# A change to a kernel

A Trainium2 kernel in raw Bass. Each change is traced through the code before it is run; then its result is given, and at the end why.

## The inputs

From the reference program:

~~~python
D_MODEL = 1024
BATCH = 1
SEQ = 512
DEPTH = 1
CHUNK = 64
Q_BLOCK = 128
N_MEM = 256
MIX_WIDTH = D_MODEL
FOX_WIDTH = MIX_WIDTH // 2
HGRN_WIDTH = MIX_WIDTH - FOX_WIDTH
FOX_HEAD_DIM = 64
FOX_HEADS = FOX_WIDTH // FOX_HEAD_DIM
HGRN_KEY_DIM = 128
HGRN_HEADS = HGRN_WIDTH // HGRN_KEY_DIM
HGRN_VAL_DIM = HGRN_WIDTH // HGRN_HEADS
X_HEADS = 4
X_HEAD_DIM = D_MODEL // X_HEADS
D_FF = 4 * D_MODEL
EPS = 1e-6
SPLITS = (FOX_WIDTH, FOX_WIDTH, FOX_WIDTH, FOX_HEADS, HGRN_WIDTH, HGRN_WIDTH, HGRN_WIDTH, HGRN_WIDTH)
IN_COLS = sum(SPLITS)
DEPTH_2 = 2
GRID_W = 64
POOL_WINDOWS = (2, 4, 8, 16)
N_POOL_GROUPS = 4
POOL_GROUP_DIM = D_MODEL // 8
POOL_DIM = N_POOL_GROUPS * POOL_GROUP_DIM
ATT_HEADS = 8
ATT_KV_HEADS = 2
ATT_HEAD_DIM = D_MODEL // 16
ATT_Q_DIM = ATT_HEADS * ATT_HEAD_DIM
ATT_KV_DIM = ATT_KV_HEADS * ATT_HEAD_DIM
ROPE_THETA = 10000.0
EVEN_IN_DIM = POOL_DIM + ATT_Q_DIM + 2 * ATT_KV_DIM
EVEN_MIX_DIM = POOL_DIM + ATT_Q_DIM
MLSTM_HEADS = 8
CONV_K = 5
def setup_inputs(seed=0):
    out = dict(first_inputs(seed))
    for name, value in second_inputs(seed + 1).items():
        if name != "x":
            out[name + "_2"] = value
    return out
def setup_inputs(seed=0):
    import zlib
    import numpy as np
    out = dict(_drawn_inputs(seed))
    spreads = {}
    factors = {'norm_mix_g': 3.332,
     'hgrn_lb_logits': 8.0,
     'hgrn_norm_g': 6.187,
     'norm_x_g': 8.0,
     'norm_mem_g': 8.0,
     'norm_ff_g': 2.985,
     'ev_b_pool_2': 6.106,
     'ev_q_gain_2': 8.0,
     'ev_k_gain_2': 8.0,
     'od_conv_b_2': 25.502}
    for name, (base, spread) in spreads.items():
        noise = np.random.default_rng([zlib.crc32(name.encode()), seed]).standard_normal(out[name].shape)
        drawn = base * np.exp(spread * noise) if base else spread * noise
        out[name] = __import__('jax').numpy.asarray(drawn.astype(out[name].dtype))
    for name, factor in factors.items():
        out[name] = (out[name] * factor).astype(out[name].dtype)
    return out
~~~

## The kernel

This version passes the check below. Parts that the changes do not touch are left out, as marked.

~~~python
from contextlib import ExitStack
import numpy as np
import concourse.bass as bass
from concourse import mybir
F32 = mybir.dt.float32
F32R = mybir.dt.float32r
BF16 = mybir.dt.bfloat16
U32 = mybir.dt.uint32
ALU = mybir.AluOpType
ACT = mybir.ActivationFunctionType
AX = mybir.AxisListType.X
P = 128
D = 1024
S = 512
# ... lines 15 to 32 left out
V_MIX, V_X, V_MEM, V_FF, V_FINAL, V_LB, V_HG, V_C, V_BPOOL, V_SPOOL, V_CW, V_CB, V_QG, V_KG = (
    0, 8, 16, 24, 32, 40, 48, 49, 57, 61, 65, 105, 113, 114)
V_ROWS = 115
def plan():
    units = []
    def add(w, k0, kc, c0, cols, blocks=2):
        units.append((w, k0, kc, c0, cols, blocks))
# ... lines 40 to 84 left out
        for g0 in range(0, FF2, D):
            for c0 in range(g0, min(g0 + D, FF2), UC):
                add(f"ffn_w1_2.{layer}", 0, KC, c0, UC)
                add(f"ffn_w3_2.{layer}", 0, KC, c0, UC)
            for c0 in range(0, D, UC):
                add(f"ffn_w2_2.{layer}", g0 // P, min(g0 + D, FF2) // P - g0 // P, c0, UC)
    stage("end")
    return units, at
UNITS, AT = plan()
N_UNITS = len(UNITS)
BLOCK0 = [sum(u[5] for u in UNITS[:n]) for n in range(N_UNITS + 1)]
BY_ACT = [u[0].startswith("ffn_w1") for u in UNITS for _ in range(u[5])]
TAKEN = [sum(not x for x in BY_ACT[:b]) for b in range(len(BY_ACT) + 1)]
# ... lines 98 to 103 stand in the diff
        return 2 + b % 2
    return 4 + b % 2 if V_FILL[0] <= b < V_FILL[1] else b % 4
def last_in_bank(b):
    return b - 2 if FOX_FILL[0] <= b < FOX_FILL[1] or V_FILL[0] + 2 <= b < V_FILL[1] else b - 4
Q0 = {}
_q = 0
for _name, _count in (("mix_norm", 8), ("mix", 8), ("mem", 8), ("x_norm", 8), ("x_att", 8), ("ff1_norm", 8),
                      ("ff1_u", 32), ("ev_norm", 8), ("ev_mix", 8), ("ff2_0_norm", 8), ("ff2_0_u", 22),
                      ("od_norm", 8), ("od_mix", 8), ("ff2_1_norm", 8), ("ff2_1_u", 22)):
    Q0[_name] = _q
    _q += _count
ATT = {
    "fox": dict(heads=FOX_H, step0=0, pv0=0, pvh=1, q0=Q0["mix"], col0=0),
    "cross": dict(heads=X_H, step0=32, pv0=8, pvh=2, q0=Q0["x_att"], col0=0),
    "grid": dict(heads=GA_H, step0=48, pv0=16, pvh=1, q0=Q0["ev_mix"], col0=4),
}
NORMS = {n: i for i, n in enumerate(("mix", "x", "ff1", "ev", "ff2_0", "od", "ff2_1"))}
# ... lines 121 to 133 left out
def ranges(name):
    starts = sorted(v[0] for v in AT.values())
    n = AT[name][0]
    return n, starts[starts.index(n) + 1]
# ... lines 138 to 141 left out
def outputs(kind, t):
    h = t // TB
    if t % TB != TB - 1 or not 0 <= h < ATT[kind]["heads"]:
        return []
    return [2 * h, 2 * h + 1] if kind == "cross" else [h // 2] if h % 2 else []
def bass_block_pair(nc, a, out):
# ... lines 148 to 161 left out
    uH, UHOFF = place("uH", [P, KC, S], F32R)
    uL, ULOFF = place("uL", [P, KC, S], F32R)
# ... lines 164 to 166 left out
    cols = place("cols", [P, P], F32)[0]
# ... lines 168 to 171 left out
    T, TOFF = [], []
    for i in range(2):
        t, o = place(f"T{i}", [P, S], F32)
        T.append(t)
# ... lines 176 to 188 left out
    AR = top[0]
# ... lines 190 to 232 left out
    fbc = T
    frows = nc.dram_tensor("frows", [FOX_H, S], F32, kind="Internal").ap()
    fz = place("fz", [FOX_H, S], F32, TOFF[0])[0]
    frow = [place(f"frow{i}", [FOX_H, S], F32, o)[0] for i, o in enumerate((ROFF[1], ROFF[0], TOFF[1]))]
# ... lines 237 to 247 left out
    lnH = [place(f"lnH{i}", [P, TB, P], F32R, o)[0] for i, o in enumerate((ROFF[0], SSOFF))]
    lnL = [place(f"lnL{i}", [P, TB, P], F32R, o)[0] for i, o in enumerate((ROFF[1], GSOFF))]
# ... lines 250 to 264 left out
    evv = place("evv", [P, TB, P], F32, AR + 18944)[0]
# ... lines 266 to 274 left out
    wpool = place("wpool", [P, 4, P], F32, AR + 37376)[0]
    pw = [place(f"pw{i}", [P, S + 24], F32, AR + 39424 + 2176 * i)[0] for i in range(2)]
    pd = place("pd", [P, 4, S], F32, AR + 43776)[0]
# ... lines 278 to 291 left out
    hsq = T
# ... lines 293 to 299 left out
    mrows = nc.dram_tensor("mrows", [64, S], F32, kind="Internal").ap()
# ... lines 301 to 307 left out
    with ExitStack() as ctx:
        ps = [ctx.enter_context(nc.psum_tensor(f"ps{i}", [P, S], F32)) for i in range(8)]
# ... lines 310 to 315 left out
        op_t, op_hi, op_lo = sem("op_t"), sem("op_hi"), sem("op_lo")
# ... lines 317 to 345 left out
        p_done, p_mm = sem("p_done"), sem("p_mm")
# ... lines 347 to 363 left out
        def _(sp):
# ... lines 365 to 375 left out
            rows = [("norm_mix_g", V_MIX, 8), ("norm_x_g", V_X, 8), ("norm_mem_g", V_MEM, 8), ("norm_ff_g", V_FF, 8),
                    ("final_norm_g", V_FINAL, 8), ("hgrn_lb_logits", V_LB, 8), ("hgrn_norm_g", V_HG, 1), ("c_2", V_C, 8),
                    ("ev_b_pool_2", V_BPOOL, 4), ("ev_pool_scale_2", V_SPOOL, 4), ("od_conv_w_2", V_CW, 40),
# ... lines 379 to 412 left out
            sp.wait_ge(op_lo, Q0["mix"] + 8)
# ... lines 414 to 424 left out
            sp.wait_ge(op_lo, Q0["x_att"] + 8)
# ... lines 426 to 437 left out
            sp.dma_start(wpool[:], a["ev_w_pool_2"][0].rearrange("g c d -> c g d")).then_inc(ev_in, 16)
# ... lines 439 to 453 left out
            sp.wait_ge(op_lo, Q0["ev_mix"] + 8)
            gated_ffn(0)
            loads(AT["od_in"][0], AT["od_in"][0] + 2)
            sp.wait_ge(op_lo, Q0["od_norm"] + 8)
# ... lines 458 to 479 left out
        def _(pool):
# ... lines 481 to 493 left out
            for h in range(HG_H):
                for l, L in enumerate(HG_LEVELS):
# ... lines 496 to 518 left out
            pool.wait_ge(mx_done, ATT["grid"]["step0"] + 10)
            g = 0
            for grp, w in enumerate(WINDOWS):
# ... lines 522 to 533 left out
                nc.gpsimd.tensor_tensor(pd[:, grp, :], src[:, off:off + S], icnt[:, grp, :], ALU.mult).then_inc(gstep, 1)
                g += 1
                pool.wait_ge(gstep, g)
                nc.gpsimd.tensor_tensor(pd[:, grp, :], pd[:, grp, :], pu[:, grp, 8:8 + S], ALU.subtract).then_inc(p_done, 1)
# ... lines 538 to 580 left out
        def _(act):
# ... lines 582 to 586 left out
            def high(n, i=None, du=0, db=0):
# ... lines 588 to 593 left out
                nc.scalar.activation(wH[n % 2][:, 0:kc, 0:c], raw[n % 2][:, 0:kc, 0:c], ACT.Copy).then_inc(w_hi, 1)
# ... lines 595 to 614 left out
            def high_op(q, dstH, src, wait, bias=None):
                act.wait_ge(*wait)
                if bias is None:
                    nc.scalar.activation(dstH, src, ACT.Copy).then_inc(op_hi, 1)
                else:
                    nc.scalar.activation(dstH, src, ACT.Identity, bias=bias).then_inc(op_hi, 1)
            tq = [0]
            def norm_high(q0, j, shift=None):
                tq[0] += 1
                high_op(q0 + j, hnH[:, j, :], T[(q0 + j) % 2][:], (op_t, tq[0]), None if shift is None else shift(j))
            def norm_highs(q0, shift=None, unit=None):
                for j in range(KC):
                    norm_high(q0, j, shift)
                    if j == 1 and unit is not None:
                        high(unit)
            def attention(kind, beside={}):
                c = ATT[kind]
                ns = c["heads"] * TB
                width = {"cross": M_MEM, "grid": S}[kind]
                late = 3 if kind == "grid" else 0
                for s in range(ns + 7 + late):
                    g = c["step0"] + s
                    if s < ns:
                        i = s % TB
                        act.wait_ge(mx_done, g + 1)
                        act.wait_ge(tp_done, g - PR_RING + 1)
                        m = g % PR_RING
                        nc.scalar.activation(pr[m][:, 0:width], ps[4 + g % 2][:, 0:width], ACT.Exp, bias=nmax[:, m:m + 1],
                                             accum_out=rsum[:, m:m + 1]).then_inc(ex_done, 1)
                    t = s - 3
                    if 0 <= t < ns:
                        h, i = t // TB, t % TB
                        nj = width // P
                        act.wait_ge(tp_done, c["step0"] + t + 1)
                        if i == 0 and h >= 2:
                            act.wait_ge(pv_done, c["pv0"] + c["pvh"] * (h - 1))
                        nc.scalar.activation(pT[h % 2][:, 0:nj, i * P:(i + 1) * P],
                                             ps[6 + (c["step0"] + t) % 2][:, 0:nj * P].rearrange("p (j t) -> p j t", j=nj),
                                             ACT.Copy).then_inc(pt_done, 1)
                    if s in beside:
                        beside[s]()
                    for o in outputs(kind, s - 5 - late):
                        act.wait_ge(pv_done, c["pv0"] + (o + 1 if kind == "cross" else 2 * o + 2))
                        nc.scalar.activation(uH[:, c["col0"] + o, :], ps[o % 2][:], ACT.Copy).then_inc(op_hi, 1)
            def probs(h, i):
                blocks = fpT.rearrange("p (b t) -> p b t", t=P)
                return blocks[:, i:4 * i + 1:3, :] if h % 2 == 0 else blocks[:, 7 + 3 * i:8 + 4 * i, :]
            def fox_attention():
                ns = FOX_H * TB
                for s in range(ns + 7):
                    if s < ns:
                        m, w = s % PR_RING, (s % TB + 1) * P
                        act.wait_ge(mx_done, s + 1)
                        nc.scalar.activation(fpr[m][:, 0:w], fpr[m][:, 0:w], ACT.Exp, bias=nmax[:, m:m + 1],
                                             accum_out=rsum[:, m:m + 1]).then_inc(ex_done, 1)
                    t = s - 3
                    if 0 <= t < ns:
                        w = (t % TB + 1) * P
                        act.wait_ge(tp_done, t + 1)
                        if t % TB == 0 and t >= 2 * TB:
                            act.wait_ge(pv_done, t // TB - 1)
                        nc.scalar.activation(probs(t // TB, t % TB), ps[6 + t % 2][:, 0:w].rearrange("p (b t) -> p b t", t=P),
                                             ACT.Copy).then_inc(pt_done, 1)
# ... lines 678 to 692 left out
                    if s == 29:
                        act.wait_ge(h_in, 16)
                        nc.scalar.activation(hsum[:], hraw[:], ACT.Copy).then_inc(h_cast, 1)
                    if s >= ns:
                        first_decays(s - ns)
                    for o in outputs("fox", s - 5):
                        act.wait_ge(pv_done, 2 * o + 2)
                        nc.scalar.activation(uH[:, o, :], ps[o % 2][:], ACT.Copy).then_inc(op_hi, 1)
            def decays_high(h):
# ... lines 702 to 704 left out
                nc.scalar.activation(lnH[h % 2][:], ps[4][:].rearrange("p (c d) -> p c d", c=TB), ACT.Copy).then_inc(h_lh, 1)
# ... lines 706 to 735 left out
            nc.scalar.activation(condc, cols[:, V_C:V_C + 8], ACT.Silu).then_inc(setup, 1)
            act.wait_ge(dstep, LB_SHIFTED)
            nc.scalar.activation(lbt[:, 8:16], lbt[:, 0:8], ACT.Exp).then_inc(setup, 1)
            def heads_high(x):
                o, scale = x % 4, FOX_D ** -0.5 if x < 4 else 1.0
                act.wait_ge(blk_done, x + 1)
                nc.scalar.activation((qe, ke)[x // 4][o][0:64, :], ps[x % 4][0:64, :], ACT.Copy, scale=scale)
                nc.scalar.activation((qd, kdd)[x // 4][o][64:128, :], ps[x % 4][64:128, :], ACT.Copy, scale=scale).then_inc(f_hi, 1)
# ... lines 744 to 755 left out
            for h in range(HG_H):
# ... lines 757 to 762 left out
                if h:
                    act.wait_ge(h_o, h)
                    nc.scalar.activation(ho[:, h - 1, :], ps[(h - 1) % 2][:], ACT.Copy).then_inc(h_os, 1)
# ... lines 766 to 768 left out
                nc.scalar.activation(kdT[:], ps[6][:, 0:384].rearrange("p (c d) -> p c d", c=3), ACT.Copy).then_inc(h_kts, 1)
# ... lines 770 to 774 left out
            nc.scalar.activation(ho[:, HG_H - 1, :], ps[(HG_H - 1) % 2][:], ACT.Copy).then_inc(h_os, 1)
# ... lines 776 to 782 left out
            for h in range(HG_H):
                tq[0] += 1
                high_op(Q0["mix"] + 4 + h, uH[:, 4 + h, :], T[h % 2][:], (op_t, tq[0]))
# ... lines 786 to 791 left out
            for half in range(2):
                high(n + 3 + half)
                for j in range(4 * half, 4 * half + 4):
                    high_op(Q0["mem"] + j, memH[:, j, :], mT[j % 2][:], (m_t, j + 1))
# ... lines 796 to 811 left out
            attention("cross")
# ... lines 813 to 816 left out
            n0, b0, q0 = AT["ff1"][0], AT["ff1"][1], Q0["ff1_u"]
            t0 = TAKEN[b0]
            def squared_relu(i, last=False):
                for u in range(8):
# ... lines 821 to 829 left out
                    if u < 4:
                        for c in range(2):
                            act.wait_ge(blk_taken, i * 16 + (t0 + 2 * u + c + 1))
                            nc.scalar.activation(uH[:, 2 * u + c, :], T[(q0 + c) % 2][:], ACT.Copy).then_inc(op_hi, 1)
# ... lines 834 to 836 left out
            highs_and_squares(n0 + 28, "ev", b0 + 56, 1, lambda j: cols[:, V_FINAL + j:V_FINAL + j + 1])
# ... lines 838 to 859 left out
            head_norm_square(2)
            head_norm_roots((1, 2))
            head_norm_square(3)
            high(n + 4)
            head_norm_square(4)
            head_norm_roots((3, 4))
            high(n + 5)
            def queries_high(o):
                act.wait_ge(g_roped, o + 2)
                nc.scalar.activation(gqe[o][0:64, :], evq[0:64, o, :], ACT.Copy)
                nc.scalar.activation(gqd[o][64:128, :], evq[64:128, o, :], ACT.Copy).then_inc(g_qh, 1)
            queries_high(0)
            for j in range(2):
# ... lines 873 to 882 stand in the diff
                q0 = Q0[name + "_u"]
                t0, s0 = TAKEN[b0], SILUS[b0]
                def pair(p, i=None):
                    last = 0 if i is not None else 1
                    n, b = n0 + 24 * last + 2 * p, b0 + 48 * last + 4 * p
                    taken = None if i is None else i * 16
                    for c in range(2):
                        act.wait_ge(blk_done, add(None if i is None else i * 24, b + c + 1))
                        act.wait_ge(blk_taken, add(taken, TAKEN[b] - 1 + c))
                        nc.scalar.activation(R[c][:], ps[(b + c) % 4][:], ACT.Silu).then_inc(silu_done, 1)
                    high(n + 2, i, 12, 24)
                    for c in range(2):
                        act.wait_ge(blk_taken, add(taken, TAKEN[b + 2 + c + 1]))
                        nc.scalar.activation(uH[:, 2 * p + c, :], T[(q0 + c) % 2][:], ACT.Copy).then_inc(op_hi, 1)
# ... lines 897 to 946 left out
            nc.scalar.activation(ccol[:], ps[6][:, 0:256].rearrange("p (a b) -> p a b", a=TB), ACT.Copy).then_inc(r_cols, 1)
            nc.scalar.activation(ecol[:], ps[7][:, 0:256].rearrange("p (a b) -> p a b", a=TB), ACT.Copy).then_inc(r_cols, 1)
# ... lines 949 to 960 left out
            def mixed_high(j):
                high_op(Q0["od_mix"] + j, uH[:, j, :], ps[MIX_BANK[j]][:], (n_tr, j + 1))
# ... lines 963 to 995 left out
        def _(dve):
# ... lines 997 to 1036 left out
            def low_op(q, dstL, src, dstH, bias=None):
                dve.wait_ge(op_hi, q + 1)
                if bias is None:
                    nc.vector.tensor_tensor(dstL, src, dstH.bitcast(F32), ALU.subtract).then_inc(op_lo, 1)
                else:
                    nc.vector.scalar_tensor_tensor(out=dstL, in0=src, scalar=bias, in1=dstH.bitcast(F32),
                                                   op0=ALU.add, op1=ALU.subtract).then_inc(op_lo, 1)
            def normed_steps(name, gain, q0, shift=None, bank=4):
                dve.wait_ge(bc_done, NORMS[name] + 1)
                def low(j):
                    low_op(q0 + j, hnL[:, j, :], T[(q0 + j) % 2][:], hnH[:, j, :], None if shift is None else shift(j))
                for j in range(KC):
                    if q0 + j >= 2:
                        dve.wait_ge(op_lo, q0 + j - 1)
                    ins = nc.vector.scalar_tensor_tensor(out=T[(q0 + j) % 2][:], in0=xT[:, j, :], scalar=gain(j), in1=ps[bank][:],
                                                         op0=ALU.mult, op1=ALU.mult)
                    ins.then_inc(op_t, 1)
# ... lines 1054 to 1059 left out
            def normed(name, gain, q0, shift=None, bank=4):
                inverse_root(name)
                for _ in normed_steps(name, gain, q0, shift, bank):
                    pass
            def col(c0):
                return lambda j: cols[:, c0 + j:c0 + j + 1]
# ... lines 1066 to 1078 left out
            def attention(kind, beside={}):
                c = ATT[kind]
                ns = c["heads"] * TB
                width = {"cross": M_MEM, "grid": S}[kind]
                late = 3 if kind == "grid" else 0
                for s in range(ns + 8 + late):
                    g = c["step0"] + s
                    if s < ns:
                        h, i = s // TB, s % TB
                        m = g % PR_RING
                        dve.wait_ge(sc_done, g + 1)
                        chain(nc.vector.tensor_reduce(nmraw[:, m:m + 1], ps[4 + g % 2][:, 0:width], AX, ALU.max))
                        nc.vector.tensor_scalar(nmax[:, m:m + 1], nmraw[:, m:m + 1], -1.0, None, ALU.mult).then_inc(mx_done, 1)
                    if 1 <= s <= ns:
                        m = (g - 1) % PR_RING
                        dve.wait_ge(ex_done, g)
                        chain(nc.vector.reciprocal(rinv[:, m:m + 1], rsum[:, m:m + 1]))
                        nc.vector.tensor_scalar(pr[m][:, 0:width], pr[m][:, 0:width], rinv[:, m:m + 1], None, ALU.mult).then_inc(pn_done, 1)
# ... lines 1097 to 1103 stand in the diff
                    if s < ns:
                        h, m, w = s // TB, s % PR_RING, (s % TB + 1) * P
                        dve.wait_ge(sc_done, s + 1)
                        if s >= PR_RING:
                            dve.wait_ge(tp_done, s - PR_RING + 1)
                        dve.wait_ge(f_bc[h % 2], 16 * (h // 2 + 1))
                        chain(nc.vector.tensor_tensor_reduce(fpr[m][:, 0:w], ps[4 + s % 2][:, 0:w], fbc[h % 2][:, 0:w], 1.0, -3.0e38,
                                                             ALU.subtract, ALU.max, nmraw[:, m:m + 1]))
                        nc.vector.tensor_scalar(nmax[:, m:m + 1], nmraw[:, m:m + 1], -1.0, None, ALU.mult).then_inc(mx_done, 1)
                    if 1 <= s <= ns:
                        m, w = (s - 1) % PR_RING, ((s - 1) % TB + 1) * P
                        dve.wait_ge(ex_done, s)
                        chain(nc.vector.reciprocal(rinv[:, m:m + 1], rsum[:, m:m + 1]))
                        nc.vector.tensor_scalar(fpr[m][:, 0:w], fpr[m][:, 0:w], rinv[:, m:m + 1], None, ALU.mult).then_inc(pn_done, 1)
                    beside(s)
                    for o in outputs("fox", s - 6):
                        low_op(Q0["mix"] + o, uL[:, o, :], ps[o % 2][:], uH[:, o, :])
# ... lines 1121 to 1128 left out
            nc.vector.tensor_copy(cols[:, 0:V_ROWS], ps[5][:, 0:V_ROWS]).then_inc(vec_cols, 1)
# ... lines 1130 to 1135 left out
            l0, l1 = cols[:, V_LB:V_LB + 4], cols[:, V_LB + 4:V_LB + 8]
# ... lines 1137 to 1145 left out
            chain(nc.vector.tensor_scalar(small[:, 148:149], cols[:, V_QG:V_QG + 1], GA_SCALE, None, ALU.mult))
# ... lines 1147 to 1256 left out
            for h in range(HG_H):
                dve.wait_ge(h_os, h + 1)
                chain(nc.vector.scalar_tensor_tensor(out=gg[:, h, :], in0=ho[:, h, :], scalar=cols[:, V_HG:V_HG + 1],
# ... lines 1260 to 1264 left out
            for h in range(HG_H):
                dve.wait_ge(h_bc, h + 1)
                if h >= 2:
                    dve.wait_ge(op_lo, Q0["mix"] + 4 + h - 1)
                nc.vector.tensor_tensor(T[h % 2][:], ps[(5, 6, 7, 4)[h]][:], gg[:, h, :], ALU.mult).then_inc(op_t, 1)
                low_op(Q0["mix"] + 4 + h, uL[:, 4 + h, :], T[h % 2][:], uH[:, 4 + h, :])
            n, b = AT["out"]
            def memory_chunk(j):
                dve.wait_ge(m_tr, j + 1)
                if j >= 2:
                    dve.wait_ge(op_lo, Q0["mem"] + j - 1)
                nc.vector.tensor_scalar(mT[j % 2][:], ps[4 + j % 4][:, 0:M_MEM], cols[:, V_MEM + j:V_MEM + j + 1], None,
                                        ALU.mult).then_inc(m_t, 1)
                low_op(Q0["mem"] + j, memL[:, j, :], mT[j % 2][:], memH[:, j, :])
# ... lines 1279 to 1312 left out
            attention("cross")
# ... lines 1314 to 1317 left out
            q0 = Q0["ff1_u"]
# ... lines 1319 to 1343 left out
            def hidden(u, i):
                for c in range(2):
                    b, q = b0 + 2 * u + c, q0 + 2 * u + c
                    dve.wait_ge(relu_done, i * 8 + (2 * u + c + 1))
                    dve.wait_ge(op_lo, i * 8 + (q - 1))
                    nc.vector.scalar_tensor_tensor(out=T[q % 2][:], in0=ps[b % 4][:], scalar=0.0, in1=R[c][:],
                                                   op0=ALU.max, op1=ALU.mult).then_inc(blk_taken, 1)
                for c in range(2):
                    q = q0 + 2 * u + c
                    dve.wait_ge(op_hi, i * 8 + (q + 1))
                    nc.vector.tensor_tensor(uL[:, 2 * u + c, :], T[q % 2][:], uH[:, 2 * u + c, :].bitcast(F32),
                                            ALU.subtract).then_inc(op_lo, 1)
# ... lines 1356 to 1366 left out
            chain(nc.vector.tensor_tensor(gm, modp[:, 8:16], cols[:, V_FINAL:V_FINAL + 8], ALU.mult))
# ... lines 1368 to 1383 left out
            for j in range(KC):
                nc.vector.scalar_tensor_tensor(out=xT[:, j, :], in0=xT[:, j, :], scalar=cols[:, V_FINAL + j:V_FINAL + j + 1],
# ... lines 1386 to 1393 left out
            def head_gain(p):
                j = HEAD_ORDER[p]
                dve.wait_ge(g_rs, p + 1)
                gain = small[:, 148:149] if j < 4 else cols[:, V_KG:V_KG + 1]
                nc.vector.scalar_tensor_tensor(out=evq[:, j, :], in0=evq[:, j, :], scalar=gain, in1=gs[:, j, :],
                                               op0=ALU.mult, op1=ALU.mult).then_inc(g_n, 1)
            def rotate(p):
                j = HEAD_ORDER[p]
                dve.wait_ge(g_rot, p + 1)
                chain(nc.vector.tensor_tensor(T[p % 2][:], ps[ROPE_BANK[p]][:], sinb[:], ALU.mult))
                chain(nc.vector.tensor_tensor(evq[:, j, :], evq[:, j, :], cosb[:], ALU.mult))
                nc.vector.tensor_tensor(evq[:, j, :], evq[:, j, :], T[p % 2][:], ALU.add).then_inc(g_roped, 1)
            def take_pool(j):
                take(b + 6 + j, pu[:, j, 8:8 + S], ps[(b + 6 + j) % 4][:])
# ... lines 1408 to 1419 left out
            nc.vector.tensor_copy(evv[:], ps[4][:].rearrange("p (a c) -> p a c", a=TB)).then_inc(v_row, 1)
            take_pool(0)
            head_gain(3)
            head_gain(4)
            take_pool(1)
            rotate(1)
            rotate(2)
            def queries_low(o):
                dve.wait_ge(g_qh, o + 1)
                nc.vector.tensor_tensor(gqe[o][64:128, :], evq[0:64, o, :], gqe[o][0:64, :].bitcast(F32), ALU.subtract)
                nc.vector.tensor_tensor(gqd[o][0:64, :], evq[64:128, o, :], gqd[o][64:128, :].bitcast(F32),
                                        ALU.subtract).then_inc(g_ql, 1)
            def keys_low(j):
                dve.wait_ge(g_kd, j + 1)
                nc.vector.tensor_tensor(kdL[:, j, :], ps[DUP_BANK[j]][:], kdH[:, j, :].bitcast(F32), ALU.subtract).then_inc(g_kl, 1)
            queries_low(0)
            take_pool(2)
            rotate(3)
            rotate(4)
# ... lines 1439 to 1450 stand in the diff
                name = f"ff2_{layer}"
                n0, b0 = AT[name]
                q0 = Q0[name + "_u"]
                def pair(p, i=None):
                    last = 0 if i is not None else 1
                    blocks, chunks = (None, None) if i is None else (i * 24, i * 8)
                    for c in range(2):
                        b, q = b0 + 48 * last + 4 * p + 2 + c, q0 + 16 * last + 2 * p + c
                        dve.wait_ge(silu_done, add(chunks, SILUS[b - 2] + 1))
                        dve.wait_ge(blk_done, add(blocks, b + 1))
                        dve.wait_ge(op_lo, add(chunks, q - 1))
                        nc.vector.tensor_tensor(T[(q0 + c) % 2][:], ps[b % 4][:], R[c][:], ALU.mult).then_inc(blk_taken, 1)
                    for c in range(2):
                        q = q0 + 16 * last + 2 * p + c
                        dve.wait_ge(op_hi, add(chunks, q + 1))
                        nc.vector.tensor_tensor(uL[:, 2 * p + c, :], T[(q0 + c) % 2][:], uH[:, 2 * p + c, :].bitcast(F32),
                                                ALU.subtract).then_inc(op_lo, 1)
# ... lines 1468 to 1499 left out
            def convolution(j):
                for k in range(CONV_K):
                    tap = cols[:, V_CW + 8 * k + j:V_CW + 8 * k + j + 1]
                    src = cz[:, j, k:k + S]
                    if k == 0:
                        chain(nc.vector.tensor_scalar(cy[:, j, :], src, tap, cols[:, V_CB + j:V_CB + j + 1], ALU.mult, ALU.add))
# ... lines 1506 to 1518 left out
            dve.wait_ge(op_lo, Q0["od_norm"] + 8)
# ... lines 1520 to 1592 left out
            def mixed_low(j):
                low_op(Q0["od_mix"] + j, uL[:, j, :], ps[MIX_BANK[j]][:], uH[:, j, :])
# ... lines 1595 to 1627 left out
        def _(pe):
# ... lines 1629 to 1646 left out
            def feature_unit(n, xh, xl, tokens=S, need=None, i=None, du=0, dt=0, ds=0, beside=None, between=None, whole=False):
                units, taken, silus = (None,) * 3 if i is None else (i * du, i * dt, i * ds)
                unit_ready(n, units)
                kc = UNITS[n][2]
                blocks = range(UNITS[n][5])
                def chunk(c, k):
                    cs = slice(c * P, (c + 1) * P)
                    ins = parts(ps[(BLOCK0[n] + c) % 4][:, 0:tokens], (wH[n % 2][:, k, cs], wL[n % 2][:, k, cs]),
                                (xh[:, k, :], xl[:, k, :]), k == 0, k == kc - 1)
                    if k == kc - 1:
                        ins.then_inc(blk_done, 1)
                if need is None:
                    for c in blocks:
                        if c and between is not None:
                            between()
                        bank_free(BLOCK0[n] + c, taken, silus)
                        for k in range(kc):
                            if c == 0 and k == kc // 2:
                                unit_whole(n, units)
                            chunk(c, k)
                else:
                    for c in blocks:
                        bank_free(BLOCK0[n] + c, taken, silus)
                    for k in range(kc):
                        if beside is not None:
                            beside(k)
                        pe.wait_ge(op_lo if whole else op_hi, need(k))
                        if k == kc // 2:
                            unit_whole(n, units)
                        for c in blocks:
                            cs = slice(c * P, (c + 1) * P)
                            for w in (wH, wL):
                                nc.tensor.matmul(ps[(BLOCK0[n] + c) % 4][:, 0:tokens], w[n % 2][:, k, cs], xh[:, k, :],
                                                 start=w is wH and k == 0, stop=False)
                        pe.wait_ge(op_lo, need(k))
                        for c in blocks:
                            cs = slice(c * P, (c + 1) * P)
                            ins = nc.tensor.matmul(ps[(BLOCK0[n] + c) % 4][:, 0:tokens], wH[n % 2][:, k, cs], xl[:, k, :],
                                                   start=False, stop=k == kc - 1)
                            if k == kc - 1:
                                ins.then_inc(blk_done, 1)
            def token_block(n, b, tbs, xh, xl, c0=0, width=UC):
                bank_free(b)
                for pos, tb in enumerate(tbs):
# ... lines 1691 to 1695 left out
            def token_unit(n, xh, xl, blocks=((0, 1), (2, 3))):
                unit_ready(n)
                unit_whole(n)
                for c, tbs in enumerate(blocks):
# ... lines 1700 to 1717 left out
            def chunks_of(q0):
                return lambda k: q0 + k + 1
            def all_chunks_of(q0):
                return lambda k: q0 + KC
            def attention(kind):
                c = ATT[kind]
                ns = c["heads"] * TB
                if kind == "cross":
                    pe.wait_ge(blk_taken, TAKEN[BLOCK0[AT["xo"][0]]])
                def scores(g, h, i):
                    hp, blk, ts = (h % 2) * 64, h // 2, slice(i * P, (i + 1) * P)
# ... lines 1729 to 1731 left out
                    if kind == "cross":
# ... lines 1733 to 1743 left out
                def values(h, j=None):
                    hp = (h % 2) * 64
                    if not j:
                        pe.wait_ge(pt_done, c["step0"] + TB * h + TB)
                    if kind == "cross":
                        for cc in range(2):
                            if h:
                                pe.wait_ge(op_lo, c["q0"] + 2 * (h - 1) + cc + 1)
                            for m in range(2):
                                ins = nc.tensor.matmul(ps[cc][:], xv[:, m, h * UC + cc * P:h * UC + (cc + 1) * P],
                                                       pT[h % 2][:, m, :], start=(m == 0), stop=(m == 1))
                            ins.then_inc(pv_done, 1)
                        return
                    if h == 0 and j == 0:
# ... lines 1758 to 1764 stand in the diff
                        ins.then_inc(pv_done, 1)
                for s in range(ns + (4 if kind == "cross" else 7)):
                    if s < ns:
                        scores(c["step0"] + s, s // TB, s % TB)
                    t = s - 3
                    if 0 <= t < ns:
                        g, i = c["step0"] + t, t % TB
                        nj = {"cross": 2, "grid": TB}[kind]
                        pe.wait_ge(pn_done, g + 1)
                        if g >= 2:
                            pe.wait_ge(pt_done, g - 1)
# ... lines 1776 to 1781 stand in the diff
                        values((s - 4) // TB)
            pe.wait_ge(cst_in, 16)
            for tb in range(TB):
                pe.wait_ge(x_in[tb], 16)
            for j in range(KC):
                if j >= 2:
                    pe.wait_ge(x_cols, j - 1)
                for tb in range(TB):
                    ins = nc.tensor.transpose(ps[6 + j % 2][:, tb * P:(tb + 1) * P], xtok[:, tb, j * P:(j + 1) * P], ident)
                ins.then_inc(x_tr, 1)
            pe.wait_ge(vec_in, 16 * 19)
            nc.tensor.transpose(ps[5][:, 0:V_ROWS], vrow[0:V_ROWS, :], ident[0:V_ROWS, 0:V_ROWS]).then_inc(vec_tr, 1)
            nc.tensor.transpose(ps[5][:, 128:224], brow[0:96, :], ident[0:96, 0:96]).then_inc(vec_tr, 1)
# ... lines 1795 to 1797 left out
            for u in range(5):
                feature_unit(n + u, hnH, hnL, need=chunks_of(Q0["mix_norm"]) if u == 0 else None)
# ... lines 1800 to 1826 left out
            def fox_attention():
# ... lines 1828 to 1830 left out
                for s in range(ns + 4):
# ... lines 1832 to 1852 left out
                    if 0 <= t < ns and t % TB == TB - 1:
                        h = t // TB
                        hp = (h % 2) * 64
                        pe.wait_ge(pt_done, t + 1)
                        if h % 2 == 0 and h >= 4:
                            pe.wait_ge(op_lo, Q0["mix"] + h // 2 - 1)
                        blocks = fpT.rearrange("p (b t) -> p b t", t=P)
                        for j in range(TB):
                            ins = nc.tensor.matmul(ps[h // 2 % 2][hp:hp + 64, j * P:S], fv[:, j, h * 64:(h + 1) * 64],
                                                   blocks[:, 4 * j:3 * j + 4, :] if h % 2 == 0 else blocks[:, 7 + 4 * j:17 + j:3, :], start=(j == 0), stop=(j == TB - 1))
                        ins.then_inc(pv_done, 1)
                    for x in {31: ("T",), 33: (0, 1), 34: (2, 3), 35: (4, 5, 6, 7, 8)}.get(s, ()):
                        decays(0, x)
            def decays(h, x):
                if x == "T":
# ... lines 1868 to 1911 left out
            for h in range(HG_H):
                for l in range(8):
# ... lines 1914 to 1943 left out
                    if h + 1 < HG_H:
                        for x in {0: ("T",), 2: (0,), 3: (1,), 4: (2, 3), 5: (4, 5), 6: (6, 7), 7: (8,)}.get(l, ()):
                            decays(h + 1, x)
            head_out(HG_H - 1)
            def output_chunks(u, ks):
                n = AT["out"][0] + u
                for k in ks:
                    if k >= KC // 2:
                        pe.wait_ge(op_lo, Q0["mix"] + k + 1)
                    if k == KC // 2:
                        unit_whole(n)
                    for c in range(2):
                        cs = slice(c * P, (c + 1) * P)
                        ins = parts(ps[(BLOCK0[n] + c) % 4][:], (wH[n % 2][:, k, cs], wL[n % 2][:, k, cs]),
                                    (uH[:, k, :], uL[:, k, :]), k == 0, k == KC - 1)
                        if k == KC - 1:
                            ins.then_inc(blk_done, 1)
            pe.wait_ge(op_lo, Q0["mix"] + KC // 2)
# ... lines 1962 to 1978 left out
            for u in range(1, 4):
                if u == 1:
                    output_chunks(1, range(KC // 2, KC))
                else:
                    feature_unit(n + u, uH, uL)
# ... lines 1984 to 1986 left out
                for j in range(4 * u - 4, 4 * u):
                    if j >= 4:
                        pe.wait_ge(op_lo, Q0["mem"] + j - 3)
# ... lines 1990 to 1993 left out
            for u in range(8):
                if u < 4:
                    feature_unit(n + u, memH, memL, M_MEM, need=chunks_of(Q0["mem"]) if u == 0 else None)
# ... lines 1997 to 2002 left out
            for u, n in enumerate(range(*ranges("xq"))):
                feature_unit(n, hnH, hnL, need=chunks_of(Q0["x_norm"]) if u == 0 else None)
            attention("cross")
            for u, n in enumerate(range(*ranges("xo"))):
                feature_unit(n, uH, uL, need=all_chunks_of(Q0["x_att"]) if u == 0 else None, whole=True)
# ... lines 2008 to 2017 left out
            def squared_relu(i, last=False):
                for u in range(8):
                    if u < 4:
                        feature_unit(n0 + u, hnH, hnL, need=chunks_of(Q0["ff1_norm"]) if u == 0 else None, i=i, du=8, dt=16)
                    else:
                        feature_unit(n0 + u, uH, uL, need=(lambda k: i * 8 + (Q0["ff1_u"] + k + 1)) if u == 4 else None,
# ... lines 2024 to 2048 left out
                                     stop=True).then_inc(g_rot, 1)
            def keys_twice():
                rotations((3, 4))
                for j in range(2):
                    pe.wait_ge(g_roped, 2 + j)
                    nc.tensor.matmul(ps[DUP_BANK[j]][:], cst[:, C_DUP0 + j, :], evq[:, 4, :], start=True, stop=True).then_inc(g_dup, 1)
            feature_unit(n, hnH, hnL, need=chunks_of(Q0["ev_norm"]))
            feature_unit(n + 1, hnH, hnL, between=lambda: head_norm_sums((0,)))
            feature_unit(n + 2, hnH, hnL, between=lambda: head_norm_sums((1, 2)))
            rotations((0,))
            pe.wait_ge(blk_taken, TAKEN[BLOCK0[n] + 2])
            for tb in range(TB):
                ins = nc.tensor.transpose(ps[4][:, tb * P:(tb + 1) * P], evf[:, tb * P:(tb + 1) * P], ident)
            ins.then_inc(v_tr, 1)
# ... lines 2063 to 2076 stand in the diff
                q0 = Q0[name + "_u"]
                with pe.Fori(0, 2) as i:
                    for u in range(12):
                        if u < 8:
                            feature_unit(n0 + u, hnH, hnL, need=chunks_of(Q0[name + "_norm"]) if u == 0 else None,
                                         i=i, du=12, dt=16, ds=8)
                        else:
                            feature_unit(n0 + u, uH, uL, need=(lambda k: i * 8 + (q0 + k + 1)) if u == 8 else None,
                                         i=i, du=12, dt=16, ds=8)
                        if layer == 0:
                            conditioning_sums(1, i, u)
                for u in range(24, 30):
                    feature_unit(n0 + u, hnH, hnL)
                for u in range(30, 34):
                    feature_unit(n0 + u, uH, uL, need=chunks_of(q0 + 16) if u == 30 else None)
# ... lines 2092 to 2095 left out
            for u in range(4):
                feature_unit(n + u, hnH, hnL, need=chunks_of(Q0["od_norm"]) if u == 0 else None)
            feature_unit(n + 4, hnH, hnL)
# ... lines 2099 to 2148 left out
            def scores_half(h, d):
                if h >= ML_H:
                    return
                hp = (h % 2) * 64
                for j in range(2 * d, 2 * d + 2):
                    if h:
                        pe.wait_ge(l_a, 8 * (h - 1) + 4 + j + 1)
                    nc.tensor.matmul(ps[j][:], cy[hp:hp + 64, 4 + h // 2, j * P:(j + 1) * P], cy[hp:hp + 64, h // 2, :],
                                     start=True, stop=True).then_inc(l_qk, 1)
            def head_transposes(j):
# ... lines 2159 to 2161 left out
                elif j < 6:
                    pe.wait_ge(op_lo, Q0["od_mix"] + j - 1)
# ... lines 2164 to 2187 left out
            for u, n in enumerate(range(*ranges("od_out"))):
                feature_unit(n, uH, uL, need=chunks_of(Q0["od_mix"]) if u == 0 else None,
# ... lines 2190 to 2200 left out
def constants():
# ... lines 2202 to 2220 left out
    for l, L in enumerate(HG_LEVELS):
# ... lines 2222 to 2224 left out
    for l, L in enumerate(HG_LEVELS):
# ... lines 2226 to 2233 left out
    rope = np.stack([np.cos(ang)[:, lane].T, np.sin(ang)[:, lane].T]).astype(np.float32)
# ... lines 2235 to 2241 left out
def kernel(**inputs):
# ... lines 2243 to 2250 left out
    for name, value in given.items():
        arrays[f"in_{name}_dram"] = value
        aps[name] = nc.dram_tensor(f"in_{name}_dram", value.shape, _mybir.dt.from_np(value.dtype), kind="ExternalInput").ap()
    out = nc.dram_tensor("out_0_dram", (1, S, D), _mybir.dt.float32, kind="ExternalOutput").ap()
# ... lines 2255 to 2257 left out
~~~

## The check

Each version is built for the chip and then run in the instruction-level simulator with its race detector on. The run must end, and the outputs must be finite and agree with the reference within bounds. A version can fail by a data race, a semaphore race, a deadlock, NaN or inf, wrong values, a read of memory that it has not written, or a refusal by the build. The simulator fills memory that was never written with NaN and refuses most reads of bytes that still belong to an earlier tile. The race detector takes semaphore waits and drains, with what follows from them, as order. Queue order serves between TensorE's matmuls and transposes, except in the row-tile case below; on another engine it does not order a compute instruction's write after an earlier compute instruction's read, whatever the distance. It also counts as data races, when nothing orders them, two engines on one PSUM bank and 32-partition quadrant, reads included; two matmuls from different row tiles of one tiling mode into one bank and quadrant; and two Pool instructions in which different Q7 cores both read or both write the same 16 partitions, the cores being counted from each operand's start partition. A wait on an engine's compute instruction covers its earlier compute instructions. Most reads of SBUF or PSUM bytes last written under another tensor's name are refused, padding included.

## Change 1, to the kernel above

~~~diff
--- before.py
+++ after.py
@@ -98,6 +98,9 @@
 SILUS = [sum(x for x in BY_ACT[:b]) for b in range(len(BY_ACT) + 1)]
 FOX_UNIT = 7
 FOX_FILL = (BLOCK0[FOX_UNIT], BLOCK0[AT["out"][0]])
+MIX_OUT = (0, 3, 6, 7)
+MIX_POOL = (1, 2, 4, 5)
+POOL_STEP = (17, 19, 25, 27)
 V_FILL = (BLOCK0[AT["od_in"][0] + 10], BLOCK0[AT["od_in"][0] + 13])
 def bank(b):
     if FOX_FILL[0] <= b < FOX_FILL[1]:
@@ -873,10 +876,11 @@
                 act.wait_ge(g_dup, j + 1)
                 nc.scalar.activation(kdH[:, j, :], ps[DUP_BANK[j]][:], ACT.Copy).then_inc(g_kd, 1)
             queries_high(1)
-            attention("grid", {2: lambda: queries_high(2), 6: lambda: queries_high(3)})
-            for j in range(4):
+            def pool_high(j):
                 tq[0] += 1
-                high_op(Q0["ev_mix"] + 4 + j, uH[:, j, :], T[j % 2][:], (op_t, tq[0]))
+                high_op(Q0["ev_mix"] + MIX_POOL[j], uH[:, j, :], T[j % 2][:], (op_t, tq[0]))
+            attention("grid", {2: lambda: queries_high(2), 6: lambda: queries_high(3),
+                               **{s + 1: lambda j=j: pool_high(j) for j, s in enumerate(POOL_STEP)}})
             def gated_ffn(layer):
                 name = f"ff2_{layer}"
                 n0, b0 = AT[name]
@@ -1097,7 +1101,8 @@
                     if s in beside:
                         beside[s]()
                     for o in outputs(kind, s - 6 - late):
-                        low_op(c["q0"] + o, uL[:, c["col0"] + o, :], ps[o % 2][:], uH[:, c["col0"] + o, :])
+                        low_op(c["q0"] + (MIX_OUT[o] if kind == "grid" else o), uL[:, c["col0"] + o, :], ps[o % 2][:],
+                               uH[:, c["col0"] + o, :])
             def fox_attention(beside):
                 ns = FOX_H * TB
                 for s in range(ns + 8):
@@ -1439,12 +1444,15 @@
             keys_low(0)
             keys_low(1)
             queries_low(1)
-            attention("grid", {0: lambda: take_pool(3), 4: lambda: queries_low(2), 8: lambda: queries_low(3)})
-            for j in range(4):
+            def pool_scaled(j):
                 dve.wait_ge(p_mm, j + 1)
                 nc.vector.tensor_scalar(T[j % 2][:], ps[2 + j % 2][:], cols[:, V_BPOOL + j:V_BPOOL + j + 1],
                                         cols[:, V_SPOOL + j:V_SPOOL + j + 1], ALU.add, ALU.mult).then_inc(op_t, 1)
-                low_op(Q0["ev_mix"] + 4 + j, uL[:, j, :], T[j % 2][:], uH[:, j, :])
+            def pool_low(j):
+                low_op(Q0["ev_mix"] + MIX_POOL[j], uL[:, j, :], T[j % 2][:], uH[:, j, :])
+            attention("grid", {0: lambda: take_pool(3), 4: lambda: queries_low(2), 8: lambda: queries_low(3),
+                               **{s + 1: lambda j=j: pool_scaled(j) for j, s in enumerate(POOL_STEP)},
+                               **{s + 2: lambda j=j: pool_low(j) for j, s in enumerate(POOL_STEP)}})
             n, b = AT["ev_out"]
             residual_and_sums(b, "ff2_0", mcol(mod, 0, 2))
             def gated_ffn(layer):
@@ -1758,7 +1766,7 @@
                         pe.wait_ge(v_row, 1)
                         pe.wait_ge(blk_taken, TAKEN[BLOCK0[AT["ev_out"][0]]])
                     if j == 0 and h % 2 == 0 and h >= 4:
-                        pe.wait_ge(op_lo, c["q0"] + h // 2 - 1)
+                        pe.wait_ge(op_lo, c["q0"] + MIX_OUT[h // 2 - 2] + 1)
                     ins = nc.tensor.matmul(ps[h // 2 % 2][hp:hp + 64, :], evv[:, j, (h // 4) * 64:(h // 4) * 64 + 64],
                                            pT[h % 2][:, j, :], start=(j == 0), stop=(j == TB - 1))
                     if j == TB - 1:
@@ -1776,6 +1784,8 @@
                         for j in range(nj):
                             ins = nc.tensor.transpose(ps[6 + g % 2][:, j * P:(j + 1) * P], pr[g % PR_RING][:, j * P:(j + 1) * P], ident)
                         ins.then_inc(tp_done, 1)
+                    if kind == "grid" and s in POOL_STEP:
+                        pool_product(POOL_STEP.index(s))
                     if kind == "grid" and s >= 7:
                         values((s - 7) // TB, (s - 7) % TB)
                     if kind == "cross" and s >= 4 and (s - 4) % TB == TB - 1:
@@ -2063,14 +2073,16 @@
             feature_unit(n + 3, hnH, hnL, between=lambda: head_norm_sums((3, 4)))
             rotations((1, 2))
             feature_unit(n + 4, hnH, hnL, between=keys_twice)
-            attention("grid")
-            for j in range(4):
+            def pool_product(j):
                 pe.wait_ge(p_done, j + 1)
                 if j >= 2:
-                    pe.wait_ge(op_lo, Q0["ev_mix"] + 4 + j - 1)
+                    pe.wait_ge(op_lo, Q0["ev_mix"] + MIX_POOL[j - 2] + 1)
                 nc.tensor.matmul(ps[2 + j % 2][:], wpool[:, j, :], pd[:, j, :], start=True, stop=True).then_inc(p_mm, 1)
+            attention("grid")
+            def mixed(k):
+                return Q0["ev_mix"] + max((MIX_POOL + MIX_OUT)[:k + 1]) + 1
             for u, n in enumerate(range(*ranges("ev_out"))):
-                feature_unit(n, uH, uL, need=all_chunks_of(Q0["ev_mix"]) if u == 0 else None, whole=True)
+                feature_unit(n, uH, uL, need=mixed if u == 0 else None, whole=True)
             def gated_ffn(layer):
                 name = f"ff2_{layer}"
                 n0, b0 = AT[name]
~~~

### Trace

1. The hunks in order.
 - Constants `MIX_OUT = (0, 3, 6, 7)`, `MIX_POOL = (1, 2, 4, 5)`, `POOL_STEP = (17, 19, 25, 27)`.
 - ACT: `pool_high(j)` moves into the grid attention at s = 18, 20, 26, 28. It touches `T[j % 2]`, `uH[:, j, :]`, `op_t`, `op_hi`.
 - DVE `attention`: the `low_op` index becomes `MIX_OUT[o]` for grid.
 - DVE: `pool_scaled` at 18, 20, 26, 28 and `pool_low` at 19, 21, 27, 29. They touch banks 2 and 3, T, `uL`, `p_mm`, `op_t`, `op_lo`.
 - PE `values`: the wait before reusing bank 0 or 1 takes the new index.
 - PE: `pool_product` at s = 17, 19, 25, 27, into banks 2 and 3.
 - PE: `ev_out` unit 0 takes `need=mixed` instead of `all_chunks_of`.

2. Do ACT and DVE count operands in the same order? ACT emits output o at `outputs(kind, s - 8)`: t = 7, 15, 23, 31, so s = 15, 23, 31, 39. With pools at 18, 20, 26, 28 the sequence is out0, pool0, pool1, out1, pool2, pool3, out2, out3, with indices 0, 1, 2, 3, 4, 5, 6, 7. DVE emits outputs at s = 16, 24, 32, 40 and pool lows at 19, 21, 27, 29, giving the same sequence. ACT runs to s = 41 and DVE to 42, so 39 and 40 are reached. The dictionary keys do not collide with 0, 2, 4, 6, 8, and `j=j` binds each lambda. The numbering agrees.

3. Can the T ring race? `pool_scaled(2)` overwrites `T[0]`, read by `pool_high(0)` and `pool_low(0)`. `pool_product(2)` waits `op_lo` for `MIX_POOL[0] + 1` = 2 operands; `pool_scaled(2)` then waits `p_mm` 3. That covers DVE's low read, and the low itself waited for ACT. j = 3 waits for 3 operands, the same shape. For j = 0, 1 the earlier users are `rotate(4)` and `rotate(3)`. `queries_low(3)` at s = 8 waits `g_qh` 4, which follows ACT's wait `g_roped` 5, so the rotations have completed. The four `op_t` increments still meet `tq` in order. Closed.

4. Can the new waits deadlock? PE at s = 17 waits `p_done` 1. The Pool engine starts at `mx_done` step0 + 10, which DVE reaches at s = 9 and PE's scores through s = 9 suffice for. `take_pool(3)` is at DVE s = 0. DVE at s = 18 waits `p_mm` 1, issued by PE at s = 17 after scores 17; ACT at s = 18 waits `op_t` after finishing its exp for 18. PE at s = 19 needs probabilities for t = 16, normalised at DVE s = 17. At s = 25, `op_lo` 2 comes from DVE s = 19; at s = 27, 3 comes from DVE s = 21. No cycle appears in the printed lines; the Pool's inner waits are left out.

5. Are banks 2 and 3 free at s = 17? Grid uses banks 4 and 5 for scores, 6 and 7 for transposes, 0 and 1 for values. At s = 7 `values` waits `blk_taken` for everything before `ev_out`, so the projection blocks have been evacuated. A DUP or ROPE read precedes DVE's and ACT's grid loops, whose later semaphores PE has already waited on. `pool_product(2)` rewriting bank 2 waits for the `pool_low(0)` operand, later on DVE than the bank read. Closed. Operands are SBUF fp32 with K = 128, legal for TensorE as before.

6. Values into banks 0 and 1: h = 4 waits `MIX_OUT[0] + 1` = 1 and h = 6 waits `MIX_OUT[1] + 1` = 4. These are exactly the low reads of out0 and out1. At PE s = 23 for h = 4 and s = 31 for h = 6, DVE s = 16 and 24 need nothing later from PE. Closed.

7. Does `mixed` cover the operands? The k order is pool 0 to 3, then out 0 to 3, since `col0=4`. The thresholds above Q0 are 2, 3, 5, 6, 6, 6, 7, 8. Each covers the chunk read at that k, both `uH` and `uL`. Operands are sound.

8. Does `mixed` cover the output banks? The old wait at k = 0 was Q0 + 8, so nothing was written before every read of banks 0 to 3. Now `feature_unit` runs `bank_free`, waits `op_lo` Q0 + 2 and issues `start=... k == 0` matmuls into `ps[(BLOCK0[n] + c) % 4]` for both c. out2 is read from `ps[0]` at DVE s = 32 (index 6) and out3 from `ps[1]` at ACT s = 39 and DVE s = 40 (index 7). These reads are proved finished only at k = 6 and k = 7.

9. Does another wait order them? PE's last `pn_done` wait, for t = 31, is met at DVE s = 32, before that step's `low_op` of out2. The last `pt_done` wait is ACT s = 34, after ACT's out2 read but before out3. Nothing covers DVE's `ps[0]` read or either read of `ps[1]`. `bank_free` goes by block-taken counts, and attention outputs do not increment `blk_taken` on the printed lines. For banks 2 and 3, `pool_scaled(3)` at DVE s = 28 precedes the s = 32 increment, so those are safe.

10. Which banks does unit 0 take? The deciding block counts are partly in omitted lines. From the printed ones: q and k are 8 blocks; the fifth unit is the narrow gate, 1 or 2; two value units give 4; eight HGRN units give 16. That makes 29 or 30 at `out`. `out`, memory, `xq`, `xo` add multiples of 4 on the likely plan, ff1 adds 64, `ev_in` adds 10. `ev_out` then starts at 3 or 0 modulo 4, so its first banks are 3 and 0, or 0 and 1. Only a start at 2 would miss banks 0 and 1, and that count is not supported by what is printed.

11. Consequence: a matmul writes bank 0 while DVE may still read out2 there, or bank 1 while ACT and DVE read out3. The Trainium skill's PSUM page says two engines on one bank and quadrant at once collide, and asks for a semaphore guard by bank.

12. Forecast: reordering, T reuse and pool products hold. The early start of `ev_out` removes the wait that kept banks 0 and 1 from being overwritten, so an unordered PSUM access is the likeliest first failure. The reservation is the hidden block count.

Verdict before the run: it fails with a data race (chance of passing: 40 in 100).

### Result

The version failed with a data race.

~~~text
PsumBankConflict: PSUM bank conflict (core 0): PE WRITE(ps0) and the earlier DVE READ(ps0) both use PSUM bank 0, partitions 0-31, and nothing orders them: the earlier instruction is DVE instruction #1078 and engine PE is only synchronized with DVE instructions through #1077.
Prior Instruction I-5721 : DVE TensorTensor wait:S[op_hi]>=95 out=[dt.float32r@uL_59_set+3072:[[4096, 128], [1, 512]]] in=[dt.float32@ps0_set:[[512, 128], [1, 512]], dt.float32@uH_58_set+3072:[[4096, 128], [1, 512]]] op=AluOpType.subtract  update:S[op_lo]++1
Current Instruction I-12394 :  PE Matmult out=[dt.float32@ps0_set:[[512, 128], [1, 512]]] in=[dt.float32r@uH_58_set:[[4096, 128], [1, 512]], dt.float32r@wH0_51_set+128:[[2048, 128], [1, 128]]] start_tensor_calc=True stop_tensor_calc=False tile_size=(128, 128) tile_position=(0, 0) 
~~~

## Trying a fix

Steps 8 to 10 found this. DVE's `op_hi>=95` and `uL` offset 3072 are out2; PE's weight offset 128 is unit 0's second block, so its banks are 3 and 0. `mixed` must demand out2, `MIX_OUT[2] + 1`, from `k == 0`; out3's bank 1 waits safely.

~~~diff
--- before.py
+++ after.py
@@ -2081,5 +2081,5 @@
             attention("grid")
             def mixed(k):
-                return Q0["ev_mix"] + max((MIX_POOL + MIX_OUT)[:k + 1]) + 1
+                return Q0["ev_mix"] + max((MIX_POOL + MIX_OUT)[:k + 1] + (MIX_OUT[2],)) + 1
             for u, n in enumerate(range(*ranges("ev_out"))):
                 feature_unit(n, uH, uL, need=mixed if u == 0 else None, whole=True)
~~~

The thresholds above Q0 become seven times 7, then 8. The first wait covers out2's ACT and DVE reads of bank 0 and the pool's earlier reads of bank 3. Bank 1 is first written by the next unit, after the wait for 8. DVE reaches operand 7 without anything later from PE, so no cycle arises. The reservation is a later fault in left-out lines that the first stop hid. Chance of passing: 88 in 100.

The patched version passed the check.

The pass confirms that waiting for out2 before unit 0's first matmul orders its bank 0 write, with out3 still left to `k == 7`; the patched version was not run on a chip. The patch cures the fault. It gives up the start of unit 0 on pool chunks before out2 is done, and holds its bank 3 block as well. By the printed code a wait before the second block's first matmul, inside `feature_unit`, would also order the bank 0 write. It was not run, and because both blocks are written within each `k`, it would let only the first block's two matmuls of `k == 0` go ahead.

## Why change 1 failed

By the Trainium skill's PSUM page, engines must be kept apart by bank and quadrant, because overlapping accesses raise an error and can corrupt data. A per-chunk operand wait does not give that: it orders reads of `uH` and `uL`, while the first matmuls overwrite banks. In the passing kernel `all_chunks_of` held k = 0 until every output had been read from its bank. A chip is exposed too; whether the two accesses would overlap in time was not run.

The trace in hindsight. The forecast was right. Steps 8 and 9 decided it, finding the bank 0 read outside the `pn_done` wait and proved finished only at k = 6.

Step 10 rested on left-out lines and offered "3 and 0, or 0 and 1"; the result settles it as 3 and 0.

Step 11 is false in "or bank 1 while ACT and DVE read out3": unit 0 writes only banks 3 and 0, and bank 1 is first written by unit 1, after the wait for all eight operands. The patched version kept the wait for out3 at k = 7 and passed.

Step 5 on the DUP and ROPE banks and step 9 on `bank_free` also rested on left-out lines; the results do not contradict them.

To carry over. When one wait for all operands becomes a wait per chunk, check which PSUM banks the first matmuls overwrite as well as which operands they read. The old wait may also have been what ordered the last reads of those banks.
